# A change to a kernel

A Trainium2 kernel in Tile for eight cores. Each change is traced through the code before it is run; then its result is given, and at the end why.

## The inputs

From the reference program:

~~~python
D_MODEL = 1024
BATCH = 1
SEQ = 512
DEPTH = 2
N_MIXERS = 2
N_HEADS = 16
A_LATENT = 128
A_VHEAD = 64
IDX_HEADS = 8
IDX_DIM = 64
TOPK_MAX = 256
Q_BLOCK = 128
B_KV_HEADS = 2
B_HEAD_DIM = 64
WINDOW = 128
D_FF = ((8 * D_MODEL + 3 * 256 - 1) // (3 * 256)) * 256
REL_BUCKETS = 32
REL_MAX_DIST = 128
EPS = 1e-6
A_SIZES = [N_HEADS * A_LATENT, A_LATENT, IDX_HEADS * IDX_DIM, IDX_DIM, IDX_HEADS]
A_IN = sum(A_SIZES)
B_SIZES = [N_HEADS * B_HEAD_DIM, B_KV_HEADS * B_HEAD_DIM, B_KV_HEADS * B_HEAD_DIM]
B_IN = sum(B_SIZES)
N_A_LAYERS = (DEPTH + 1) // 2
N_B_LAYERS = DEPTH // 2
kernel_name = "hybrid_dsa_swa_sink_t5bias_swiglu"
_drawn_inputs = setup_float32
def setup_float32(seed: int = 0) -> dict:
    key = jax.random.key(0)
    ks = jax.random.split(key, 20)
    f = jnp.float32
    def w(k, shape, fan_in):
        return jax.random.normal(k, shape, f) * (fan_in ** -0.5)
    def gain(k, shape):
        return 1.0 + 0.02 * jax.random.normal(k, shape, f)
    return {
        "x": jax.random.normal(ks[0], (BATCH, SEQ, D_MODEL), f),
        "rel_bias": 0.5 * jax.random.normal(ks[1], (REL_BUCKETS, N_HEADS), f),
        "attn_norm": gain(ks[2], (DEPTH, D_MODEL)),
        "ffn_norm": gain(ks[3], (DEPTH, D_MODEL)),
        "final_norm": gain(ks[4], (D_MODEL,)),
        "a_w_in": w(ks[5], (N_A_LAYERS, D_MODEL, A_IN), D_MODEL),
        "a_latent_norm": gain(ks[6], (N_A_LAYERS, A_LATENT)),
        "a_w_uv": w(ks[7], (N_A_LAYERS, N_HEADS, A_LATENT, A_VHEAD), A_LATENT),
        "a_w_out": w(ks[8], (N_A_LAYERS, N_HEADS * A_VHEAD, D_MODEL), N_HEADS * A_VHEAD),
        "b_w_in": w(ks[9], (N_B_LAYERS, D_MODEL, B_IN), D_MODEL),
        "b_b_in": 0.02 * jax.random.normal(ks[10], (N_B_LAYERS, B_IN), f),
        "b_sinks": 0.5 * jax.random.normal(ks[11], (N_B_LAYERS, N_HEADS), f),
        "b_w_out": w(ks[12], (N_B_LAYERS, N_HEADS * B_HEAD_DIM, D_MODEL), N_HEADS * B_HEAD_DIM),
        "b_b_out": 0.02 * jax.random.normal(ks[13], (N_B_LAYERS, D_MODEL), f),
        "ffn_w_gate_up": w(ks[14], (DEPTH, D_MODEL, 2 * D_FF), D_MODEL),
        "ffn_w_down": w(ks[15], (DEPTH, D_FF, D_MODEL), D_FF),
    }
def setup_float32(seed=0):
    import zlib
    import numpy as np
    out = dict(_drawn_inputs(seed))
    spreads = {}
    factors = {'ffn_norm': 2.842,
     'final_norm': 8.289,
     'a_latent_norm': 6.796,
     'b_b_in': 21.914,
     'b_sinks': 31.51,
     'b_b_out': 18.451}
    for name, (base, spread) in spreads.items():
        noise = np.random.default_rng([zlib.crc32(name.encode()), seed]).standard_normal(out[name].shape)
        drawn = base * np.exp(spread * noise) if base else spread * noise
        out[name] = __import__('jax').numpy.asarray(drawn.astype(out[name].dtype))
    for name, factor in factors.items():
        out[name] = (out[name] * factor).astype(out[name].dtype)
    return out
def setup_inputs():
    return {k: jnp.asarray(v).astype(jnp.bfloat16) for k, v in setup_float32(0).items()}
~~~

## The kernel

This version passes the check below. Parts that the changes do not touch are left out, as marked.

~~~python
import ml_dtypes
import numpy as np
import concourse.bass as bass
from concourse import mybir
G8 = [list(range(8))]
BF = mybir.dt.bfloat16
F32 = mybir.dt.float32
AF = mybir.ActivationFunctionType
ALU = mybir.AluOpType
AX = mybir.AxisListType
NEG = -1e30
DFF_C = 352
EPS = 1e-6
ALL = ("core_a", "core_b", "hbm")
def input_shard_spec():
    return {
        "rel_bias": (None, ALL),
        "a_w_uv": (None, ALL, None, None),
        "a_w_out": (None, ALL, None),
        "b_sinks": (None, ALL),
        "b_w_out": (None, ALL, None),
        "ffn_w_down": (None, ALL, None),
    }
def _bucket(n):
    n = np.maximum(n, 0)
    nf = np.maximum(n, 16).astype(np.float32)
    large = 16 + (np.log(nf / np.float32(16)) / np.float32(np.log(8.0)) * np.float32(16)).astype(np.int32)
    large = np.minimum(large, 31)
    return np.where(n < 16, n, large)
def _consts():
    c = {}
    p = np.arange(128)
    eye = np.eye(128, dtype=np.float32)
    c["eyes"] = np.concatenate([eye, eye[::-1]], axis=1).astype(ml_dtypes.bfloat16)
    z = np.zeros((128, 208 + 128), np.float32)
    z[p, 96 + p % 16] = 1.0
    z[2 * ((p % 64) // 16) + p // 64, 208 + p] = 1.0
    c["sel"] = z
    for name, m, w0, blocks in (("cm1", 48, 128, {1: 0}), ("cm2", 64, 256, {2: 0, 3: 1})):
        cm = np.full((8, m, w0), NEG, np.float32)
        for core in range(8):
            for blk, x in blocks.items():
                w = 64 * (blk + 1)
                for hf in range(2):
                    for t in range(16):
                        tok = 128 * blk + 16 * core + t
                        s = hf * w + np.arange(w)
                        cm[core, 16 * (hf * 2 + x) + t, :w] = np.where(s <= tok, -1e-25 * s, NEG)
        c[name] = cm
    oh = np.zeros((33, 768), np.float32)
    x = np.arange(384)
    rel = 255 - x
    b = _bucket(rel)
    oh[b, x] = 1.0
    oh[31, :384] -= 1.0
    oh[32, :384] = (rel < 0)
    oh[b, 384 + x] += 1.0
    oh[32, 384:] = (rel < 0) | (rel >= 128)
    c["oh"] = oh.astype(ml_dtypes.bfloat16)
    return c
class Plan:
    LAT = 0.16
    def __init__(self, slots):
        self.eng = {}
        self.done = {}
        self.slots = {k: [0.0] * n for k, n in slots.items()}
        self.run_list = []
        self.fill = None
        self.slack = 0.02
    def add(self, gen, at=0.0, prio=None, first=None):
        self.run_list.append([gen, first, at, prio or (lambda: (0, 0))])
# ... lines 72 to 93 left out
    def _step(self, item, token):
        try:
            item[1] = item[0].send(token)
            item[1]["at"] = item[2]
        except StopIteration:
            self.run_list.remove(item)
    def go(self):
        for it in list(self.run_list):
# ... lines 102 to 105 left out
        while self.run_list:
# ... lines 107 to 115 left out
            if rq["pick"]:
                rq["eng"] = {rq["pick"]: rq["alt"][rq["pick"]]}
            if "PE" in rq["eng"] and self.fill:
                self.fill(t - self.eng.get("PE", 0.0))
            for e, d in rq["eng"].items():
                self.eng[e] = t + d
                end = max(end, t + d)
            if rq["dma"]:
                end = max(t + 0.55, self.eng.get("dma", 0.0)) + rq["dma"]
                self.eng["dma"] = end
                end += 0.3
            for tag in rq["alloc"]:
                s = self.slots[tag]
                k = min((v, k) for k, v in enumerate(s) if v is not None)[1]
                s[k] = None
                rq["held"].append((tag, k))
# ... lines 132 to 137 left out
            self._step(it, token)
def rq(eng, deps=(), alloc=(), held=None, free=(), sets=None, dma=0.0, alt=None, bias=None):
    return dict(eng=eng, deps=deps, alloc=list(alloc), held=[] if held is None else held, free=free, sets=sets, dma=dma, alt=alt, bias=bias or {})
def mm(n, cols=128):
    return n * max(0.035, 0.062 * cols / 128)
def act(cols):
    return (cols + 130) / 1200.0
def dve(cols):
    return (cols + 65) / 960.0
def kernel(tc, ins, outs):
    nc = tc.nc
    ins = {k: v[:] for k, v in ins.items()}
    pid = nc.partition_id()
    C = _consts()
    d_eyes = nc.inline_tensor(C["eyes"], name="c_eyes")
    d_sel = nc.inline_tensor(C["sel"], name="c_sel")
    d_cm1 = nc.inline_tensor(C["cm1"], name="c_cm1")
    d_cm2 = nc.inline_tensor(C["cm2"], name="c_cm2")
    d_oh = nc.inline_tensor(C["oh"], name="c_oh")
    line = nc.dram_tensor("bias_line", [2, 768], BF)
    with tc.sbuf_pool(name="w", bufs=1) as wp, tc.sbuf_pool(name="s", bufs=1) as sp, \
            tc.psum_pool(name="pbig", bufs=1) as pbig, tc.psum_pool(name="pfl", bufs=1) as pfl, tc.manual_schedule():
        def big(slot, shape, dt=F32):
            if isinstance(slot, tuple):
                slot = slot[1]
            return pbig.tile(shape, dt, name=f"big{slot}", tag=f"b{slot}")
        zf = sp.tile([128, 512], BF, name="zf")
        nc.vector.memset(zf[:], 0.0)
        flt = pfl.tile([128, 512], F32, name="flt")
        def keep_warm(n):
            for _ in range(n):
                nc.tensor.matmul(flt[:], lhsT=zf[:, 0:128], rhs=zf[:], start=True, stop=True)
        fpool = tc.sbuf_pool(name="f", bufs=1)
        fp = fpool.__enter__()
        nc.scalar.preload_act_table_set("natural_log_exp_and_others")
        kvh = pid // 4
        xrow = fp.tile([64, 1024], BF, name="xrow")
        xv = ins["x"][0].rearrange("(b r t) d -> b r t d", b=4, r=8)
        eyes = sp.tile([128, 256], BF, name="eyes")
        vec = fp.tile([16, 128], BF, name="vec")
        win = ins["a_w_in"][0].rearrange("(k p) f -> p k f", p=128)
        w_cq = fp.tile([128, 8, 712], BF, name="w_cq")
        rbx = fp.tile([33, 2], BF, name="rbx")
        oh = fp.tile([33, 768], BF, name="oh")
        self_ = sp.tile([128, 336], F32, name="self")
        latg = fp.tile([64, 128], BF, name="latg")
        cm1 = sp.tile([48, 128], F32, name="cm1")
        cm2 = sp.tile([64, 256], F32, name="cm2")
        w_q = wp.tile([128, 8, 256], BF, name="w_q")
        def load_cq(e, k):
            e.dma_start(out=w_cq[:, k:k + 2], in_=win[:, k:k + 2, 2048:2760])
        nc.gpsimd.dma_start(out=rbx[0:32, :], in_=ins["rel_bias"])
        nc.gpsimd.dma_start(out=oh[:], in_=d_oh[:])
        nc.scalar.dma_start(out=eyes[:], in_=d_eyes[:])
        for b in range(4):
            nc.sync.dma_start(out=xrow[16 * b:16 * b + 16, :], in_=xv[b, bass.ds(pid, 1)].rearrange("o t d -> (o t) d"))
        load_cq(nc.scalar, 0)
        nc.scalar.dma_start(out=vec[:], in_=ins["attn_norm"].rearrange("l (k p) -> (l k) p", p=128))
        load_cq(nc.sync, 2)
        load_cq(nc.scalar, 4)
        load_cq(nc.sync, 6)
        nc.gpsimd.dma_start(out=self_[:], in_=d_sel[:])
        nc.gpsimd.dma_start(out=latg[:], in_=ins["a_latent_norm"].to_broadcast([64, 128]))
        nc.sync.dma_start(out=w_q[:], in_=win[:, :, bass.ds(pid * 256, 256)])
        nc.sync.dma_start(out=cm1[:], in_=d_cm1[bass.ds(pid, 1)].rearrange("o p f -> (o p) f"))
        nc.sync.dma_start(out=cm2[:], in_=d_cm2[bass.ds(pid, 1)].rearrange("o p f -> (o p) f"))
        ident = eyes[:, 0:128]
        anti = eyes[:, 128:256]
        nc.vector.memset(rbx[32:33, :], NEG)
        ones = sp.tile([128, 128], BF, name="ones")
        nc.vector.memset(ones[:], 1.0)
        epsc = sp.tile([128, 1], F32, name="epsc")
        nc.vector.memset(epsc[:], EPS)
        vec2 = sp.tile([35, 128], BF, name="vec2")
        w_uv = wp.tile([128, 2, 64], BF, name="w_uv")
        w_ao = wp.tile([128, 1024], BF, name="w_ao")
        w_bq = wp.tile([128, 8, 128], BF, name="w_bq")
        w_bkv = wp.tile([128, 8, 128], BF, name="w_bkv")
        sinkb = sp.tile([128, 2], BF, name="sinkb")
        w_bo = wp.tile([128, 1024], BF, name="w_bo")
        w_gu = [wp.tile([128, 8, 2, 384], BF, name=f"w_gu{l}") for l in range(2)]
        w_dn = [wp.tile([128, 3, 1024], BF, name=f"w_dn{l}") for l in range(2)]
        bwin = ins["b_w_in"][0].rearrange("(k p) f -> p k f", p=128)
        kx = sp.tile([128, 8, 64], F32, name="kx")
        kvx = sp.tile([128, 4, 128], BF, name="kvx")
        kvtx = sp.tile([128, 8, 64], BF, name="kvtx")
        hx = sp.tile([128, 8, 8, 64], BF, name="hx")
        mx1 = sp.tile([128, 3, 128], BF, name="mx1")
        mx2 = sp.tile([128, 4, 256], BF, name="mx2")
        rsx = [[sp.tile([128, 8, 8, 16], BF, name=f"rsx{s}_{b}") for b in range(4)] for s in range(4)]
        agx = [[sp.tile([128, 8, 8, 16], BF, name=f"agx{s}_{b}") for b in range(4)] for s in range(3)]
        ox = sp.tile([128, 4, 1024], BF, name="ox")
        outsx = [kx[:], kvx[:], kvtx[:], hx[:], mx1[:], mx2[:], ox[:]] + [t[:] for r in rsx for t in r] + [t[:] for r in agx for t in r]
        NS = 6 + 16 + 12 + 4
        with tc.collective(replica_groups=G8, shared_outs=outsx, sems=NS) as cc:
            slot = [0]
            def send(dst, src, acq=None, **kw):
                s = cc.sems[slot[0]]
                slot[0] += 1
                inc = cc.remote_dma_broadcast_einops(dst, src, remote_sem=s, **kw)
                cc.wait_inc(s, inc, acquire=[dst if acq is None else acq])
            qbd = fp.tile([128, 3, 2, 4, 16], F32, name="qbd")
            nc.gpsimd.memset(qbd[:], 0.0)
            selw = fp.tile([128, 3, 208], F32, name="selw")
            nc.gpsimd.memset(selw[:], 0.0)
            nc.gpsimd.memset(vec2[:], 0.0)
            for l in range(2):
                nc.gpsimd.memset(w_gu[l][:, :, :, 352:384], 0.0)
            keep_warm(8)
            lsb = fp.tile([2, 768], BF, name="lsb")
            lps = [big(5 + v, [2, 384]) for v in range(2)]
            for v in range(2):
                nc.tensor.matmul(lps[v][:], lhsT=rbx[:], rhs=oh[:, 384 * v:384 * v + 384], start=True, stop=True)
            nc.scalar.copy(lsb[:, 0:384], lps[0][:])
            nc.vector.tensor_copy(lsb[:, 384:768], lps[1][:])
            nc.sync.dma_start(out=line[:], in_=lsb[:])
            hk = sp.tile([128, 2, 2, 256], BF, name="hk")
            hank = [hk[:, 0], hk[:, 1]]
            def load_hank():
                for v in range(2):
                    base = line[0:1, 384 * v:384 * v + 256]
                    nc.sync.dma_start(out=hk[:, v], in_=bass.AP(base.tensor, base.offset, [[1, 128], [768, 2], [1, 256]]))
            load_hank()
            xps = [big(i, [128, 4, 64], BF) for i in range(2)]
            for k in range(8):
                nc.tensor.transpose(xps[k // 4][:, k % 4, :], xrow[:, 128 * k:128 * k + 128], ident[0:64, 0:64])
            gps = big(2, [128, 16], BF)
            nc.tensor.transpose(gps[:], vec[:], ident[0:16, 0:16])
            keep_warm(1)
            gA = sp.tile([128, 16], F32, name="gA")
            nc.vector.tensor_copy(gA[:], gps[:])
            xg0 = fp.tile([128, 8, 64], F32, name="xg0")
            sq0 = fp.tile([128, 8, 64], BF, name="sq0")
            hh = fp.tile([128, 8, 64], BF, name="hh")
            hl = fp.tile([128, 8, 64], BF, name="hl")
            x0 = fp.tile([128, 8, 64], F32, name="x0")
            hv = [slice(0, 4), slice(4, 8)]
            for i in range(2):
                nc.scalar.activation(sq0[:, hv[i]], xps[i][:], AF.Square)
                nc.vector.tensor_tensor(out=xg0[:, hv[i]], in0=xps[i][:], in1=gA[:, hv[i]].unsqueeze(2).to_broadcast([128, 4, 64]), op=ALU.mult)
            rs0 = fp.tile([128, 64], F32, name="rs0")
            for i in range(2):
                nc.scalar.copy(hh[:, hv[i]], xg0[:, hv[i]])
                nc.vector.tensor_tensor(out=hl[:, hv[i]], in0=xg0[:, hv[i]], in1=hh[:, hv[i]], op=ALU.subtract)
            sm0 = big(2, [128, 512])
            ss0 = sm0[:, 0:64]
            for k in range(8):
                nc.tensor.matmul(ss0, lhsT=ones[:], rhs=sq0[:, k, :], start=(k == 0), stop=(k == 7))
            def rstd(out, ss, d):
                nc.scalar.activation(out, ss, AF.Ln, scale=1.0 / d, bias=epsc[0:ss.shape[0], 0:1])
                nc.scalar.activation(out, out, AF.Exp, scale=-0.5)
            rstd(rs0[:], ss0, 1024)
            for i in range(2):
                nc.scalar.copy(x0[:, hv[i]], xps[i][:])
            h0 = fp.tile([128, 8, 64], BF, name="h0")
            nc.vector.tensor_tensor(out=h0[:], in0=xg0[:], in1=rs0[:].unsqueeze(1).to_broadcast([128, 8, 64]), op=ALU.mult)
            kps = big(3, [72, 64])
            qps = [big(5, [128, 64])[:], big(6, [128, 64])[:], big(4, [128, 64])[:], big(2, [128, 64])[:]]
            keep_warm(3)
            for c in range(4):
                for i, h in enumerate((hh, hl)):
                    for k in (2 * c, 2 * c + 1):
                        st, en = (k == 0 and i == 0), (k == 7 and i == 1)
                        nc.tensor.matmul(kps[:], lhsT=w_cq[:, k, 640:712], rhs=h[:, k, :], start=st, stop=en)
                        for f in range(4):
                            nc.tensor.matmul(qps[f], lhsT=w_cq[:, k, 128 + 128 * f:256 + 128 * f], rhs=h[:, k, :], start=st, stop=en)
                if c < 2:
                    keep_warm(1)
            ki = fp.tile([128, 64], F32, name="ki")
            wT = fp.tile([8, 48], F32, name="wT")
            nc.vector.tensor_tensor(out=ki[0:64, :], in0=kps[0:64, :], in1=rs0[0:64, :], op=ALU.mult)
            nc.vector.tensor_tensor(out=ki[64:128, :], in0=kps[0:64, :], in1=rs0[0:64, :], op=ALU.mult)
            send(kx[:], ki[:], repeat="R p f -> S p R f")
            send(hx[:], h0[:], repeat="R p k t -> S p R k t")
            nc.scalar.copy(wT[:], kps[64:72, 16:64])
            for f in range(4):
                for par in range(2):
                    pp = slice(64 * par, 64 * par + 64)
                    e = nc.vector.tensor_copy if f < 2 else nc.scalar.copy
                    e(qbd[pp, :, par, f, :], qps[f][pp, 16:64].rearrange("p (g t) -> p g t", g=3))
            cps = big(4, [64, 128])
            for k in range(8):
                nc.tensor.matmul(cps[:], lhsT=h0[:, k, :], rhs=w_cq[:, k, 0:128], start=(k == 0), stop=(k == 7))
            wps2 = big(2, [128, 3, 16])
            nc.tensor.matmul(wps2[:].rearrange("p g t -> p (g t)"), lhsT=self_[0:8, 208:336], rhs=wT[:], start=True, stop=True)
            wtmp = fp.tile([128, 3, 16], F32, name="wtmp")
            nc.vector.tensor_tensor(out=wtmp[:], in0=wps2[:], in1=self_[:, 96:112].unsqueeze(1).to_broadcast([128, 3, 16]), op=ALU.mult)
            csq = fp.tile([64, 128], F32, name="csq")
            css = fp.tile([64, 1], F32, name="css")
            nc.scalar.activation(csq[:], cps[:], AF.Square, accum_out=css[:])
            crs = fp.tile([64, 1], F32, name="crs")
            rstd(crs[:], css[:], 128)
            nc.gpsimd.tensor_copy(selw[:, :, 96:112], wtmp[:])
            kv = fp.tile([64, 128], BF, name="kv")
            gkv = nc.vector.scalar_tensor_tensor(out=kv[:], in0=cps[:], scalar=crs[:, 0:1], in1=latg[:], op0=ALU.mult, op1=ALU.mult)
            sc1 = sp.tile([48, 128], F32, name="sc1")
            sc2 = sp.tile([64, 256], F32, name="sc2")
            rw = [fp.tile([128, 128 * (g + 2)], F32, name=f"rw{g}") for g in range(3)]
            fin = [None, None]
            def dots(bk, g, c0, n, eng):
                dps = big(bk, [128, 512])
                nb = n // 128
                nc.tensor.matmul(dps[:, 0:n].rearrange("p (b r t) -> p b r t", r=8, t=16), lhsT=qbd[:, g].rearrange("p a j t -> p (a j t)"),
                                 rhs=kx[:].rearrange("p r (b t) -> p b r t", b=4)[:, c0 // 128:c0 // 128 + nb], start=True, stop=True)
                if eng:
                    nc.scalar.activation(rw[g][:, c0:c0 + n], dps[:, 0:n], AF.Relu)
                else:
                    nc.vector.tensor_scalar(out=rw[g][:, c0:c0 + n], in0=dps[:, 0:n], scalar1=0.0, scalar2=None, op0=ALU.max)
            def headsum(sps, m, gs, xs):
                last = (gs[-1], 1)
                for g in gs:
                    n = 64 * (g + 2)
                    for hf_ in range(2):
                        x = xs[g] + hf_ * 2
                        nc.tensor.matmul(sps[:, 0:n], lhsT=selw[:, g, 96 - 16 * x:96 - 16 * x + m], rhs=rw[g][:, hf_ * n:hf_ * n + n], start=(g == gs[0] and hf_ == 0), stop=((g, hf_) == last))
            def topk(key, sc, m, w, rows, dst, nx):
                half = m - rows
                cost = (w + 66) / 960.0
                wk = [sp.tile([m, w], F32, name=f"wk{key}{i}") for i in range(2)]
                srt = sp.tile([m, 128], F32, name=f"srt{key}")
# ... lines 358 to 368 left out
                srt2 = sp.tile([rows, 128], F32, name=f"srt2{key}")
                nc.vector.tensor_copy(srt2[:], srt[half:m, :])
                t = yield rq({"DVE": 0.2}, [t])
                mrg = sp.tile([rows, 128], F32, name=f"mrg{key}")
# ... lines 373 to 378 left out
                msk = sp.tile([m, w], BF, name=f"msk{key}")
                nc.vector.tensor_scalar(out=msk[:], in0=sc[:], scalar1=thr[key][:, 0:1], scalar2=NEG, op0=ALU.is_lt, op1=ALU.mult)
                t = yield rq({"Pool": 0.1}, [t], dma=0.2 * nx, sets=f"mask{key}")
                send(dst[:], msk[:], repeat="R (x t) f -> S (R t) x f", sizes={"x": nx, "t": 16})
            thr = {1: sp.tile([48, 1], F32, name="thr1"), 2: sp.tile([64, 1], F32, name="thr2")}
            nc.gpsimd.memset(thr[1][:], 0.0)
            tk1 = topk(1, sc1, 48, 128, 16, mx1, 3)
            tk2 = topk(2, sc2, 64, 256, 32, mx2, 4)
# ... lines 387 to 397 left out
            kvt = fp.tile([128, 64], BF, name="kvt")
            nc.scalar.copy(kvt[:], kvps[:])
            send(kvtx[:], kvt[:], repeat="R p f -> S p R f")
            send(kvx[:], kv[:], repeat="R (b t) f -> S (R t) b f", sizes={"b": 4, "t": 16})
# ... lines 402 to 406 left out
            for b in range(4):
                t = sp.tile([128, 8, 16], F32, name=f"xT{b}")
                nc.gpsimd.tensor_copy(t[:], x0[:, :, 16 * b:16 * b + 16])
                xT.append(t)
            kvT = sp.tile([128, 512], BF, name="kvT")
            nc.gpsimd.tensor_copy(kvT[:].rearrange("p (b r t) -> p b r t", r=8, t=16), kvtx[:].rearrange("p r (b t) -> p b r t", b=4))
            fpool.__exit__(None, None, None)
            rpool = tc.sbuf_pool(name="r", bufs=4, reuse_waits="tile")
# ... lines 415 to 418 left out
            for b in range(4):
                qB[b] = sp.tile([128, 2, 128], BF, name=f"qB{b}")
                nc.gpsimd.memset(qB[b][:], 0.0)
            nc.vector.tensor_tensor(out=sc2[:], in0=sps2[:], in1=cm2[:], op=ALU.add)
            P = Plan({"big": 7})
            credit = [0.0]
            def fill(gap):
                credit[0] += max(gap, 0.0) * 0.58 / 0.263
                n = int(min(credit[0], gap / 0.28))
                credit[0] -= n
                keep_warm(n)
            P.fill = fill
            inflight = [gkv]
            def gated(out, in_, after=None):
                dma = nc.sync.dma_start(out=out, in_=in_)
                g = inflight[-2] if len(inflight) > 1 else inflight[0]
                if after is None:
                    g = gkv
                else:
                    inflight.append(dma)
                tc.add_manual_dep(dma.ins, g.ins.name, mybir.DependencyInfo(mybir.DependencyClass.Sync, mybir.DependencyReason.DATA), reason="pace the weight loads")
            def loads():
                def ffn_parts(l):
                    gv = ins["ffn_w_gate_up"][l].rearrange("(k p) f -> p k f", p=128)
                    for j in range(2):
                        for k in range(0, 8, 4):
                            yield w_gu[l][:, k:k + 4, j, 0:352], gv[:, k:k + 4, bass.ds(pid * 352 + j * 2816, 352)]
                    yield w_dn[l][:, 0:1], ins["ffn_w_down"][l, 0:128].rearrange("(j p) d -> p j d", p=128)
                    yield w_dn[l][:, 1:2], ins["ffn_w_down"][l, 128:256].rearrange("(j p) d -> p j d", p=128)
                    yield w_dn[l][0:96, 2], ins["ffn_w_down"][l, 256:352]
                yield rq({"SP": 0.1})
                smalls = [(vec2[0:16, :], ins["ffn_norm"].rearrange("l (k p) -> (l k) p", p=128)),
                          (vec2[16:24, :], ins["final_norm"].rearrange("(k p) -> k p", p=128)),
                          (vec2[24:32, :], ins["b_b_out"][0].rearrange("(k p) -> k p", p=128)),
                          (vec2[32:33, :], ins["b_b_in"][:, bass.ds(pid * 128, 128)]),
                          (vec2[33:34, 0:64], ins["b_b_in"][:, bass.ds(kvh * 64 + 1024, 64)]),
                          (vec2[34:35, 64:128], ins["b_b_in"][:, bass.ds(kvh * 64 + 1152, 64)]),
                          (sinkb[:], ins["b_sinks"].to_broadcast([128, 2])),
                          (w_uv[:], ins["a_w_uv"][0].rearrange("h r d -> r h d")), (w_ao[:], ins["a_w_out"][0])]
                parts = list(ffn_parts(0))
                for o, i in parts[0:2]:
# ... lines 460 to 462 left out
                parts = parts[2:]
                parts += [(w_bq[:], bwin[:, :, bass.ds(pid * 128, 128)]), (w_bkv[:, :, 0:64], bwin[:, :, bass.ds(kvh * 64 + 1024, 64)]),
                          (w_bkv[:, :, 64:128], bwin[:, :, bass.ds(kvh * 64 + 1152, 64)]), (w_bo[:], ins["b_w_out"][0])]
                parts += list(ffn_parts(1))
                t = 4.0
                for n, (o, i) in enumerate(parts):
                    t = yield rq({"SP": 1.5}, [t])
                    gated(o, i, 1)
            gB = sp.tile([128, 35], F32, name="gB")
            bqs = sp.tile([128, 1], F32, name="bqs")
            def small_gains():
                h = []
                t = yield rq({"PE": 0.1}, [3.0], alloc=["big"], held=h)
                ps = big(h[0], [128, 36], BF)
                nc.tensor.transpose(ps[:, 0:35], vec2[:], ident[0:35, 0:35])
                t = yield rq({"DVE": 0.25}, [t], free=[h], sets="gB")
                nc.vector.tensor_copy(gB[:], ps[:, 0:35])
                nc.vector.tensor_scalar(out=bqs[:], in0=gB[:, 32:33], scalar1=0.125, scalar2=None, op0=ALU.mult)
            def gain(i):
                return gA[:, 8 * i:8 * i + 8] if i < 2 else gB[:, 8 * i - 16:8 * i - 8]
            def either(n, deps, **kw):
                return rq({}, deps, alt={"ACT": act(n), "DVE": dve(n)}, **kw)
            def copy(r, out, in_):
                (nc.scalar.copy if r["pick"] == "ACT" else nc.vector.tensor_copy)(out, in_)
            def scatter(stage, b, yps, t, dn):
                a = rp.tile([128, 8, 8, 16], BF, name="a2a", tag="a2a")
                tt = [0, 0]
                for hf in range(2):
                    r = either(512, [t[hf]], free=[dn[hf:hf + 1]])
                    tt[hf] = yield r
                    copy(r, a[:, 4 * hf:4 * hf + 4], yps[hf][:])
                t = yield rq({"Pool": 0.1}, tt, dma=0.73)
                send(rsx[stage][b][:], a[:], rearrange="R p S d t -> S p R d t")
                return t
            def residual(stage, b, t, gidx, bias):
                if bias:
                    yield rq({"Pool": 0.3}, ["gB"])
                    nc.gpsimd.tensor_tensor(out=xT[b][:], in0=xT[b][:], in1=gain(5).unsqueeze(2).to_broadcast([128, 8, 16]), op=ALU.add)
                h = []
                r = rq({}, [t], alloc=["big"], held=h, alt={"PE": mm(8), "DVE": 1.25}, bias={"DVE": 0.5})
# ... lines 503 to 509 left out
                else:
                    acc_t = rp.tile([128, 8, 16], F32, name="acc", tag="acc")
# ... lines 512 to 514 left out
                x = sp.tile([128, 8, 16], F32, name=f"x{stage}_{b}")
# ... lines 516 to 518 left out
                sq = rp.tile([128, 8, 16], BF, name="sq", tag="sq")
                nc.scalar.activation(sq[:], x[:], AF.Square)
                t2 = yield rq({"Pool": 0.35}, [t, "gB"])
                xg = rp.tile([128, 8, 16], F32, name="xg", tag="xg")
                nc.gpsimd.tensor_tensor(out=xg[:], in0=x[:], in1=gain(gidx).unsqueeze(2).to_broadcast([128, 8, 16]), op=ALU.mult)
                t = yield rq({"PE": mm(1)}, [t1])
                nc.tensor.matmul(ps[:, 128:256], lhsT=ones[:], rhs=sq[:].rearrange("p k t -> p (k t)"), start=True, stop=True)
                t = yield rq({"DVE": 0.2}, [t], free=[h])
                ss = rp.tile([128, 16], F32, name="ss", tag="ss")
                nc.vector.tensor_reduce(out=ss[:], in_=ps[:, 128:256].rearrange("p (k t) -> p t k", k=8), axis=AX.X, op=ALU.add)
                t = yield rq({"ACT": 0.4}, [t])
                rs = rp.tile([128, 16], F32, name="rs", tag="rs")
# ... lines 531 to 533 left out
                hb = rp.tile([128, 8, 16], BF, name="hb", tag="hb")
                (nc.vector if r["pick"] == "DVE" else nc.gpsimd).tensor_tensor(out=hb[:], in0=xg[:], in1=rs[:].unsqueeze(1).to_broadcast([128, 8, 16]), op=ALU.mult)
                return hb, t
            def gather(stage, b, hb, t):
                t = yield rq({"Pool": 0.1}, [t], dma=0.73)
                send(agx[stage][b][:], hb[:], repeat="R p k t -> S p R k t")
                return t
            def softmax(lg, cols, t, cs):
                nm = rp.tile([128, 2], F32, name="nm", tag="nm")
                sm = rp.tile([128, 2], F32, name="sm_", tag="sm_")
                rc = rp.tile([128, 2], F32, name="rc", tag="rc")
                pr = [rp3.tile([128, 520], BF, name=f"pr{h}", tag=f"pr{h}") for h in range(2)]
                dg = [rp3.tile([128, 128], BF, name=f"dg{h}", tag=f"dg{h}") for h in range(2)]
                pt = [rp3.tile([128, 4, 128], BF, name=f"pt{h}", tag=f"pt{h}") for h in range(2)]
                n = cols.stop - cols.start
                tm, te, td, tt, tv = [0, 0], [0, 0], [0, 0], [0, 0], [0, 0]
                for h in range(2):
                    tm[h] = yield rq({"DVE": dve(n)}, [t[h]])
                    nc.vector.tensor_reduce(out=nm[:, h:h + 1], in_=lg[h][:, cols], axis=AX.X, op=ALU.max, negate=True)
                for h in range(2):
                    te[h] = yield rq({"ACT": act(n) + 0.1}, [tm[h]])
                    nc.scalar.activation(pr[h][:, cols], lg[h][:, cols], AF.Exp, bias=nm[:, h:h + 1], accum_out=sm[:, h:h + 1])
                for h in range(2):
# ... lines 557 to 562 left out
                    else:
                        nc.vector.tensor_scalar(out=dg[h][:], in0=ident, scalar1=rc[:, h:h + 1], scalar2=None, op0=ALU.mult)
                    tt[h] = yield rq({"PE": mm(len(cs))}, [td[h]])
                    for i, c in enumerate(cs):
                        nc.tensor.matmul(lg[h][:, 128 * i:128 * i + 128], lhsT=pr[h][:, c:c + 128], rhs=dg[h][:], start=True, stop=True)
                m = len(cs)
                for h in range(2):
                    src = lg[h][:, 0:128 * m].rearrange("p (c t) -> p c t", c=m)
                    r = either(128 * m, [tt[h]])
                    tv[h] = yield r
                    copy(r, pt[h][:, 0:m], src)
                return pt, tv
            def attn_a(b):
# ... lines 576 to 580 left out
                for h in range(2):
                    for k in range(8):
                        nc.tensor.matmul(qp[:, h, :].rearrange("p (r t) -> p r t", r=8), lhsT=w_q[:, k, 128 * h:128 * h + 128],
                                         rhs=hx[:, :, k, 16 * b:16 * b + 16], start=(k == 0), stop=(k == 7))
                t = yield rq({"ACT": act(256)}, [t], free=[hq])
                qT = sp.tile([128, 2, 128], BF, name=f"qT{b}")
# ... lines 587 to 590 left out
                lo = max(0, n - 256)
                tl[0] = yield rq({"PE": mm(2, n) + mm(1, 256)}, [t, "hank"] + ([f"mask{min(b, 2)}"] if b else []), alloc=["big", "big"], held=hl_)
                for h in range(2):
                    if h:
                        tl[1] = yield rq({"PE": mm(2, n) + mm(1, 256)}, [])
                    lg.append(big(hl_[h], [128, 512]))
                    nc.tensor.matmul(lg[h][:, 0:n], lhsT=qT[:, h, :], rhs=kvT[:, 0:n], start=True, stop=False)
                    nc.tensor.matmul(lg[h][:, lo:n], lhsT=anti, rhs=hank[0][:, h, 256 - (n - lo):256], start=False, stop=b == 0)
                    if b > 0:
                        m = mx1[:, 0:3:2, :] if b == 1 else mx2[:, b - 2:b + 1:2, 0:64 * nk]
                        nc.tensor.matmul(lg[h][:, 0:n].rearrange("p (x s) -> p x s", x=2), lhsT=ident, rhs=m, start=False, stop=True)
                pt, tv = yield from softmax(lg, slice(0, n), tl, [128 * j for j in range(nk)])
                oT = [rp3.tile([128, 128], BF, name=f"oT{h}", tag=f"oT{h}") for h in range(2)]
                to = [0, 0]
                for h in range(2):
# ... lines 606 to 609 left out
                    to[h] = yield r
                    copy(r, oT[h][:], lg[h][:, 0:128])
                t = yield rq({"PE": mm(2)}, to)
                for h in range(2):
                    nc.tensor.matmul(lg[0][64 * h:64 * h + 64, 256:384], lhsT=w_uv[:, h, :], rhs=oT[h][:], start=True, stop=True)
                r = either(128, [t], free=[hl_])
                t = yield r
                ov = rp3.tile([128, 128], BF, name="ov", tag="ov")
                copy(r, ov[:], lg[0][:, 256:384])
                dn = []
                t = yield rq({"PE": mm(16, 64)}, [t], alloc=["big", "big"], held=dn)
                yps = [big(dn[hf], [128, 4, 8, 16]) for hf in range(2)]
                for hf in range(2):
                    for d in range(8):
                        nc.tensor.matmul(yps[hf][:, :, d, :], lhsT=w_ao[:, 128 * d:128 * d + 128], rhs=ov[:, 64 * hf:64 * hf + 64].rearrange("p (s t) -> p s t", s=4), start=True, stop=True)
                return (yield from scatter(0, b, yps, [t, t], dn))
            def ffn(l, b, t):
# ... lines 627 to 637 left out
                th = rp3.tile([128, 3, 128], F32, name="th", tag="th")
                t1 = yield rq({"ACT": act(384)}, [tj[0]])
                nc.scalar.activation(th[:], ps[0][:], AF.Exp, scale=-1.0)
                for f in range(3):
# ... lines 642 to 652 left out
                    else:
                        t1 = yield rq({"DVE": dve(384)}, [t1])
                        nc.vector.tensor_tensor(out=th[:], in0=ps[0][:], in1=th[:], op=ALU.mult)
                t = yield rq({"DVE": dve(384)}, [t1, tj[1]], free=[hg])
                ac = rp3.tile([128, 3, 128], BF, name="ac", tag="ac")
                nc.vector.tensor_tensor(out=ac[:], in0=th[:], in1=ps[1][:], op=ALU.mult)
                dn = []
                ty = [0, 0]
# ... lines 661 to 669 left out
            def attn_b(b, t):
# ... lines 671 to 675 left out
                def proj(w, out):
                    for k in range(8):
                        nc.tensor.matmul(out.rearrange("p (r t) -> p r t", r=8), lhsT=w[:, k, :], rhs=ag[:, :, k, :], start=(k == 0), stop=(k == 7))
# ... lines 679 to 685 left out
                kB[b] = sp.tile([128, 128], BF, name=f"kB{b}")
                t3 = yield rq({"DVE": 0.2}, [tk_])
                vt = rp.tile([128, 128], BF, name="vt", tag="vt")
# ... lines 689 to 692 left out
                t3 = yield rq({"PE": 0.06}, [t2])
                nc.tensor.matmul(kp[:, 2, 0:64], lhsT=vt[64:128, :], rhs=ident[64:128, 64:128], start=True, stop=True)
                t3 = yield rq({"DVE": 0.15}, [t3], free=[hq], sets=f"kv{b}")
                vB[b] = sp.tile([128, 64], BF, name=f"vB{b}")
# ... lines 697 to 702 left out
                for h in range(2):
                    tl[h] = yield rq({"PE": mm(2 * len(kbs)) + 0.03}, [t1, t2] + ([f"kv{b - 1}"] if b else []), alloc=[] if h else ["big", "big"], held=hl_)
                    lg.append(big(hl_[h], [128, 512]))
                    for kb in kbs:
                        c0 = 128 * (kb - b + 1)
                        nc.tensor.matmul(lg[h][:, c0:c0 + 128], lhsT=qB[b][:, h, :], rhs=kB[kb][:], start=True, stop=False)
                        nc.tensor.matmul(lg[h][:, c0:c0 + 128], lhsT=anti, rhs=hank[1][:, h, c0:c0 + 128], start=False, stop=True)
                    nc.tensor.matmul(lg[h][:, 256:257], lhsT=ident, rhs=sinkb[:, h:h + 1], start=True, stop=True)
# ... lines 711 to 717 left out
                ov = rp3.tile([128, 128], BF, name="ov", tag="ov")
# ... lines 719 to 726 left out
            def final(b, h, t):
# ... lines 728 to 732 left out
                orow = rp.tile([128, 8, 8, 16], BF, name="orow", tag="a2a")[0:16].rearrange("p s d t -> p (s d t)")
# ... lines 734 to 762 left out
            def rank(b):
                return lambda: (stage[b], b)
# ... lines 765 to 776 left out
~~~

## The check

Each version is built for the chip and then run in the instruction-level simulator with its race detector on. The run must end, and the outputs must be finite and agree with the reference within bounds. A version can fail by a data race, a semaphore race, a deadlock, NaN or inf, wrong values, a read of memory that it has not written, or a refusal by the build. The simulator fills memory that was never written with NaN and refuses most reads of bytes that still belong to an earlier tile. Tile gives a tile its slot at its first write; tiles of one tag take their slots in the order in which the code first writes them, while other ready work may be reordered; a deadlock over slots is found when the kernel is built.

## Change 1, to the kernel above

~~~diff
--- before.py
+++ after.py
@@ -32,9 +32,9 @@
     p = np.arange(128)
     eye = np.eye(128, dtype=np.float32)
     c["eyes"] = np.concatenate([eye, eye[::-1]], axis=1).astype(ml_dtypes.bfloat16)
-    z = np.zeros((128, 208 + 128), np.float32)
-    z[p, 96 + p % 16] = 1.0
-    z[2 * ((p % 64) // 16) + p // 64, 208 + p] = 1.0
+    z = np.zeros((128, 16 + 128), np.float32)
+    z[p, p % 16] = 1.0
+    z[2 * ((p % 64) // 16) + p // 64, 16 + p] = 1.0
     c["sel"] = z
     for name, m, w0, blocks in (("cm1", 48, 128, {1: 0}), ("cm2", 64, 256, {2: 0, 3: 1})):
         cm = np.full((8, m, w0), NEG, np.float32)
@@ -176,29 +176,31 @@
         eyes = sp.tile([128, 256], BF, name="eyes")
         vec = fp.tile([16, 128], BF, name="vec")
         win = ins["a_w_in"][0].rearrange("(k p) f -> p k f", p=128)
-        w_cq = fp.tile([128, 8, 712], BF, name="w_cq")
+        w_lat = fp.tile([128, 8, 128], BF, name="w_lat")
+        w_ki = fp.tile([128, 8, 72], BF, name="w_ki")
+        w_qi = [fp.tile([128, 2, 512], BF, name=f"w_qi{c}") for c in range(4)]
         rbx = fp.tile([33, 2], BF, name="rbx")
         oh = fp.tile([33, 768], BF, name="oh")
-        self_ = sp.tile([128, 336], F32, name="self")
+        self_ = sp.tile([128, 144], F32, name="self")
         latg = fp.tile([64, 128], BF, name="latg")
         cm1 = sp.tile([48, 128], F32, name="cm1")
         cm2 = sp.tile([64, 256], F32, name="cm2")
         w_q = wp.tile([128, 8, 256], BF, name="w_q")
-        def load_cq(e, k):
-            e.dma_start(out=w_cq[:, k:k + 2], in_=win[:, k:k + 2, 2048:2760])
+        def load_qi(e, c):
+            e.dma_start(out=w_qi[c][:], in_=win[:, 2 * c:2 * c + 2, 2176:2688])
         nc.gpsimd.dma_start(out=rbx[0:32, :], in_=ins["rel_bias"])
         nc.gpsimd.dma_start(out=oh[:], in_=d_oh[:])
         nc.scalar.dma_start(out=eyes[:], in_=d_eyes[:])
-        for b in range(4):
-            nc.sync.dma_start(out=xrow[16 * b:16 * b + 16, :], in_=xv[b, bass.ds(pid, 1)].rearrange("o t d -> (o t) d"))
-        load_cq(nc.scalar, 0)
+        nc.scalar.dma_start(out=w_ki[:], in_=win[:, :, 2688:2760])
         nc.scalar.dma_start(out=vec[:], in_=ins["attn_norm"].rearrange("l (k p) -> (l k) p", p=128))
-        load_cq(nc.sync, 2)
-        load_cq(nc.scalar, 4)
-        load_cq(nc.sync, 6)
-        nc.gpsimd.dma_start(out=self_[:], in_=d_sel[:])
+        nc.sync.dma_start(out=xrow[:].rearrange("(b t) d -> b t d", b=4), in_=xv[:, bass.ds(pid, 1)].rearrange("b o t d -> b (o t) d"))
+        load_qi(nc.scalar, 0)
+        load_qi(nc.sync, 1)
+        load_qi(nc.scalar, 2)
+        load_qi(nc.sync, 3)
+        nc.sync.dma_start(out=w_lat[:], in_=win[:, :, 2048:2176])
         nc.gpsimd.dma_start(out=latg[:], in_=ins["a_latent_norm"].to_broadcast([64, 128]))
-        nc.sync.dma_start(out=w_q[:], in_=win[:, :, bass.ds(pid * 256, 256)])
+        nc.sync.dma_start(out=self_[:], in_=d_sel[:])
         nc.sync.dma_start(out=cm1[:], in_=d_cm1[bass.ds(pid, 1)].rearrange("o p f -> (o p) f"))
         nc.sync.dma_start(out=cm2[:], in_=d_cm2[bass.ds(pid, 1)].rearrange("o p f -> (o p) f"))
         ident = eyes[:, 0:128]
@@ -237,33 +239,22 @@
                 inc = cc.remote_dma_broadcast_einops(dst, src, remote_sem=s, **kw)
                 cc.wait_inc(s, inc, acquire=[dst if acq is None else acq])
             qbd = fp.tile([128, 3, 2, 4, 16], F32, name="qbd")
-            nc.gpsimd.memset(qbd[:], 0.0)
+            nc.vector.memset(qbd[:], 0.0)
             selw = fp.tile([128, 3, 208], F32, name="selw")
-            nc.gpsimd.memset(selw[:], 0.0)
+            nc.vector.memset(selw[:], 0.0)
             nc.gpsimd.memset(vec2[:], 0.0)
             for l in range(2):
                 nc.gpsimd.memset(w_gu[l][:, :, :, 352:384], 0.0)
             keep_warm(8)
-            lsb = fp.tile([2, 768], BF, name="lsb")
-            lps = [big(5 + v, [2, 384]) for v in range(2)]
-            for v in range(2):
-                nc.tensor.matmul(lps[v][:], lhsT=rbx[:], rhs=oh[:, 384 * v:384 * v + 384], start=True, stop=True)
-            nc.scalar.copy(lsb[:, 0:384], lps[0][:])
-            nc.vector.tensor_copy(lsb[:, 384:768], lps[1][:])
-            nc.sync.dma_start(out=line[:], in_=lsb[:])
-            hk = sp.tile([128, 2, 2, 256], BF, name="hk")
-            hank = [hk[:, 0], hk[:, 1]]
-            def load_hank():
-                for v in range(2):
-                    base = line[0:1, 384 * v:384 * v + 256]
-                    nc.sync.dma_start(out=hk[:, v], in_=bass.AP(base.tensor, base.offset, [[1, 128], [768, 2], [1, 256]]))
-            load_hank()
             xps = [big(i, [128, 4, 64], BF) for i in range(2)]
             for k in range(8):
                 nc.tensor.transpose(xps[k // 4][:, k % 4, :], xrow[:, 128 * k:128 * k + 128], ident[0:64, 0:64])
             gps = big(2, [128, 16], BF)
             nc.tensor.transpose(gps[:], vec[:], ident[0:16, 0:16])
-            keep_warm(1)
+            lsb = fp.tile([2, 768], BF, name="lsb")
+            lps = [big(5 + v, [2, 384]) for v in range(2)]
+            for v in range(2):
+                nc.tensor.matmul(lps[v][:], lhsT=rbx[:], rhs=oh[:, 384 * v:384 * v + 384], start=True, stop=True)
             gA = sp.tile([128, 16], F32, name="gA")
             nc.vector.tensor_copy(gA[:], gps[:])
             xg0 = fp.tile([128, 8, 64], F32, name="xg0")
@@ -287,41 +278,54 @@
                 nc.scalar.activation(out, ss, AF.Ln, scale=1.0 / d, bias=epsc[0:ss.shape[0], 0:1])
                 nc.scalar.activation(out, out, AF.Exp, scale=-0.5)
             rstd(rs0[:], ss0, 1024)
-            for i in range(2):
-                nc.scalar.copy(x0[:, hv[i]], xps[i][:])
-            h0 = fp.tile([128, 8, 64], BF, name="h0")
-            nc.vector.tensor_tensor(out=h0[:], in0=xg0[:], in1=rs0[:].unsqueeze(1).to_broadcast([128, 8, 64]), op=ALU.mult)
+            nc.scalar.copy(lsb[:, 0:384], lps[0][:])
+            nc.scalar.copy(lsb[:, 384:768], lps[1][:])
+            nc.sync.dma_start(out=line[:], in_=lsb[:])
             kps = big(3, [72, 64])
-            qps = [big(5, [128, 64])[:], big(6, [128, 64])[:], big(4, [128, 64])[:], big(2, [128, 64])[:]]
-            keep_warm(3)
-            for c in range(4):
-                for i, h in enumerate((hh, hl)):
-                    for k in (2 * c, 2 * c + 1):
-                        st, en = (k == 0 and i == 0), (k == 7 and i == 1)
-                        nc.tensor.matmul(kps[:], lhsT=w_cq[:, k, 640:712], rhs=h[:, k, :], start=st, stop=en)
-                        for f in range(4):
-                            nc.tensor.matmul(qps[f], lhsT=w_cq[:, k, 128 + 128 * f:256 + 128 * f], rhs=h[:, k, :], start=st, stop=en)
-                if c < 2:
-                    keep_warm(1)
+            keep_warm(2)
+            for i, h in enumerate((hh, hl)):
+                for k in range(8):
+                    nc.tensor.matmul(kps[:], lhsT=w_ki[:, k, :], rhs=h[:, k, :], start=(k == 0 and i == 0), stop=(k == 7 and i == 1))
             ki = fp.tile([128, 64], F32, name="ki")
             wT = fp.tile([8, 48], F32, name="wT")
             nc.vector.tensor_tensor(out=ki[0:64, :], in0=kps[0:64, :], in1=rs0[0:64, :], op=ALU.mult)
-            nc.vector.tensor_tensor(out=ki[64:128, :], in0=kps[0:64, :], in1=rs0[0:64, :], op=ALU.mult)
+            gki = nc.vector.tensor_tensor(out=ki[64:128, :], in0=kps[0:64, :], in1=rs0[0:64, :], op=ALU.mult)
             send(kx[:], ki[:], repeat="R p f -> S p R f")
+            h0 = fp.tile([128, 8, 64], BF, name="h0")
+            nc.vector.tensor_tensor(out=h0[:], in0=xg0[:], in1=rs0[:].unsqueeze(1).to_broadcast([128, 8, 64]), op=ALU.mult)
             send(hx[:], h0[:], repeat="R p k t -> S p R k t")
             nc.scalar.copy(wT[:], kps[64:72, 16:64])
+            for i in range(2):
+                nc.scalar.copy(x0[:, hv[i]], xps[i][:])
+            def after(dma, g):
+                tc.add_manual_dep(dma.ins, g.ins.name, mybir.DependencyInfo(mybir.DependencyClass.Sync, mybir.DependencyReason.DATA), reason="order the loads")
+            after(nc.sync.dma_start(out=w_q[:], in_=win[:, :, bass.ds(pid * 256, 256)]), gki)
+            hk = sp.tile([128, 2, 2, 256], BF, name="hk")
+            hank = [hk[:, 0], hk[:, 1]]
+            for v in range(2):
+                base = line[0:1, 384 * v:384 * v + 256]
+                nc.sync.dma_start(out=hk[:, v], in_=bass.AP(base.tensor, base.offset, [[1, 128], [768, 2], [1, 256]]))
+            qps = [big(4, [128, 48])[:], big(2, [128, 48])[:], big(5, [128, 48])[:], big(6, [128, 48])[:]]
+            for c in range(4):
+                for i, h in enumerate((hh, hl)):
+                    for k in range(2):
+                        st, en = (c == 0 and k == 0 and i == 0), (c == 3 and k == 1 and i == 1)
+                        for f in range(4):
+                            nc.tensor.matmul(qps[f], lhsT=w_qi[c][:, k, 128 * f:128 * f + 128], rhs=h[:, 2 * c + k, 16:64], start=st, stop=en)
+                if c < 3:
+                    keep_warm(1)
             for f in range(4):
                 for par in range(2):
                     pp = slice(64 * par, 64 * par + 64)
                     e = nc.vector.tensor_copy if f < 2 else nc.scalar.copy
-                    e(qbd[pp, :, par, f, :], qps[f][pp, 16:64].rearrange("p (g t) -> p g t", g=3))
+                    e(qbd[pp, :, par, f, :], qps[f][pp, :].rearrange("p (g t) -> p g t", g=3))
             cps = big(4, [64, 128])
             for k in range(8):
-                nc.tensor.matmul(cps[:], lhsT=h0[:, k, :], rhs=w_cq[:, k, 0:128], start=(k == 0), stop=(k == 7))
+                nc.tensor.matmul(cps[:], lhsT=h0[:, k, :], rhs=w_lat[:, k, :], start=(k == 0), stop=(k == 7))
             wps2 = big(2, [128, 3, 16])
-            nc.tensor.matmul(wps2[:].rearrange("p g t -> p (g t)"), lhsT=self_[0:8, 208:336], rhs=wT[:], start=True, stop=True)
+            nc.tensor.matmul(wps2[:].rearrange("p g t -> p (g t)"), lhsT=self_[0:8, 16:144], rhs=wT[:], start=True, stop=True)
             wtmp = fp.tile([128, 3, 16], F32, name="wtmp")
-            nc.vector.tensor_tensor(out=wtmp[:], in0=wps2[:], in1=self_[:, 96:112].unsqueeze(1).to_broadcast([128, 3, 16]), op=ALU.mult)
+            nc.vector.tensor_tensor(out=wtmp[:], in0=wps2[:], in1=self_[:, 0:16].unsqueeze(1).to_broadcast([128, 3, 16]), op=ALU.mult)
             csq = fp.tile([64, 128], F32, name="csq")
             css = fp.tile([64, 1], F32, name="css")
             nc.scalar.activation(csq[:], cps[:], AF.Square, accum_out=css[:])
~~~

### Trace

1. Hunks in order.
- `_consts`: `c["sel"]` shrinks from 336 to 144 columns; the index bases 96 and 208 become 0 and 16.
- Loads: `w_cq` splits into `w_lat`, `w_ki` and `w_qi[0..3]`. `self_` becomes [128, 144]. The four `xrow` DMAs become one with a split partition axis. `w_q` leaves this place, and `self_` moves to the sync queue.
- `qbd` and `selw` memsets move from GpSimd to Vector. The `lps` matmuls (banks 5, 6) move behind the transposes, and `load_hank` goes.
- Projections: the `lsb` copies, `x0`, `h0`, `w_q` and `hk` move. `kps` (bank 3) gets its own loop. `qps` becomes [128, 48] in banks 4, 2, 5, 6. `after` and `gki` are new names.
- `cps`, `wps2` and `wtmp` read the new operands.

2. Column offsets. `A_SIZES` is 2048, 128, 512, 64, 8, so the segments start at 0, 2048, 2176, 2688 and 2752, and end at 2760. `w_lat` takes 2048:2176, `w_qi[c]` takes 2176:2688, and `w_ki` takes 2688:2760, which is 72 columns. The old slices `128 + 128 * f` and `640:712` of a block based at 2048 give the same columns. `w_qi[c][:, k]` holds row block 2c+k: c=0 gives 0, 1; c=1 gives 2, 3; c=3 gives 6, 7. The moving operand is `h[:, 2 * c + k, 16:64]`, so the blocks pair correctly.

3. Bytes. `w_cq` was 8·712·2 = 11392. The new tiles are 2048 + 1152 + 4·2048 = 11392. `self_` loses 768. Space does not grow.

4. Selection constants. `z[p, p % 16]` stands at columns 0..15 and is read as `self_[:, 0:16]`. The second table stands at 16..143 and is read as `self_[0:8, 16:144]`. Its row index is 2·((p%64)//16) + p//64, at most 7, so eight rows suffice. `selw[:, :, 96:112]` still receives `wtmp`, with zeros around it from the Vector memset. The GpSimd copy into `selw` comes after that memset in the code and overlaps it, so Tile draws the edge.

5. Does any accumulation group lose its sum? `kps` starts at k=0, i=0 and stops at k=7, i=1, over 16 matmuls in bank 3 alone. Each `qps[f]` starts at c=0, i=0, k=0 and stops at c=3, i=1, k=1, again 16 matmuls, each in a bank of its own. The Trainium skill's PSUM page says `first_mm` clears a whole bank on the written quadrants. `keep_warm` starts only in `flt`, which belongs to another pool and holds the eighth bank. No group is cleared midway.

6. Slot order under `tc.manual_schedule()`. Bank 2 carries `gps`, `sm0`, `qps[1]`, `wps2`. `gps` is read by `gA`, `sm0` by `rstd`, `qps[1]` by the Vector copies, each before the next tile's first write. Bank 4 carries `qps[0]`, then `cps`; the Vector `qbd` copies come between. Banks 5 and 6 carry `lps`, then `qps[2]` and `qps[3]`; the two scalar `lsb` copies come between and, for their data, need only the `lps` matmuls. Banks 0 and 1 keep `xps` until the later `x0` copies, and no new tile is taken there before them. No slot wait points backward in the code.

7. Can the new sync-queue wait close a cycle? `w_q` waits for `gki`, which needs `kps` and `rs0`, and these need `w_ki` (scalar queue) and `xrow` (sync queue, issued earlier). The `line` store ahead of it needs the `lsb` copies, which need `rbx` and `oh` from GpSimd. Nothing upstream of `gki` is issued on sync after the `w_q` load; `w_lat` and `self_` precede it. The argument order of `add_manual_dep` matches that in `gated`. `gated` has its own parameter `after`, which shadows the function harmlessly.

8. `hk` reads `line` after the store. The DMA page says one queue does not order a read after a write, so an edge is required. Store and loads name the same tensor, through `line[:]` and `base.tensor`, and Tile generates semaphores from overlapping accesses. The `w_q` load between them removes no edge. `hank` keeps its name for `attn_a` and `attn_b`.

9. Moved reads. `h0` is written before `send(hx...)` and before `cps`. `x0` is written before the GpSimd copies into `xT`. `wT` is read from `kps[64:72, 16:64]` while bank 3 is live. The order of sends remains `kx`, then `hx`, so the `cc.sems` indices stay equal. `qps[f][pp, :]` has 48 columns, split as g=3 by 16, matching `qbd[pp, :, par, f, :]`.

10. The `xrow` load. The destination is `xrow[:].rearrange("(b t) d -> b t d", b=4)`: [16 rows, 4], [1 row, 16], [1, 1024]. The source is `xv[:, bass.ds(pid, 1)]` as b, t, d with equal shape. Row 16b+t receives token 128b + 16·pid + t, which is what the four DMAs wrote; b=0 fills partitions 0..15 and b=3 fills 48..63. Does the second dimension step partitions? It does, and the DMA page warns that a non-leading dimension stepping whole partitions builds and runs but lands inside the first partition's row on the chip. Read literally, partitions 1..15 and their like would stay NaN and the transposes would read them.

11. Against that, 16·row is exactly sixteen times row, so (b, t) is one uniform run of 64 partitions and folds back to [row, 64], [1, 1024]. The warned example `(k p) f -> p k f` cannot fold. An access pattern's flat indexing also names the intended partitions, and the check is run in the simulator. Whether the fold happens before descriptors are made is not shown, so the risk stays open.

12. Left out: other readers of `w_cq`, `self_` or `load_hank` could stand in the unprinted lines 387-397 and 402-406; nothing printed points to one.

13. Weighing. Arithmetic, banks, waits and names all close. The riskiest access is the split-partition `xrow` destination, which would leave partitions unwritten if taken literally; the uniform 64-row run is what closes it. The forecast is a pass, with that risk carried.

Verdict before the run: it passes the check (chance of passing: 64 in 100).

### Result

The version read memory that it had not written, or went out of bounds.

~~~text
concourse.bass_interp.WorkerFailure: Worker process crashed during simulation: 1 (exit code 1), 2 (exit code 1), 3 (exit code 1), 4 (exit code 1), 5 (exit code 1), 6 (exit code 1), 7 (exit code 1), 8 (exit code 1)
Worker 1 raised ValueError: xrow_122: access pattern [[16384, 4], [1, 16384]] at element offset 0, with 2-byte elements, spans bytes [0, 32768) of each partition, counted from the tensor's first byte there, but the tensor's bytes there are [0, 2048). On trn2 a run past the end does not wrap into the next partition: it lands on whatever is allocated after the tensor in the same one. Keep the access inside the tensor, or allocate one tensor that covers the whole range
(The other workers' errors are in this exception's `raised`, and on stderr.)
~~~

## Why change 1 failed

Another version passed the same check. Against the failing version:

~~~diff
--- before.py
+++ after.py
@@ -193,7 +193,8 @@
         nc.scalar.dma_start(out=eyes[:], in_=d_eyes[:])
         nc.scalar.dma_start(out=w_ki[:], in_=win[:, :, 2688:2760])
         nc.scalar.dma_start(out=vec[:], in_=ins["attn_norm"].rearrange("l (k p) -> (l k) p", p=128))
-        nc.sync.dma_start(out=xrow[:].rearrange("(b t) d -> b t d", b=4), in_=xv[:, bass.ds(pid, 1)].rearrange("b o t d -> b (o t) d"))
+        for b in range(4):
+            nc.sync.dma_start(out=xrow[16 * b:16 * b + 16, :], in_=xv[b, bass.ds(pid, 1)].rearrange("o t d -> (o t) d"))
         load_qi(nc.scalar, 0)
         load_qi(nc.sync, 1)
         load_qi(nc.scalar, 2)
~~~

The fault is the destination of the merged load: `nc.sync.dma_start(out=xrow[:].rearrange("(b t) d -> b t d", b=4), ...)`. `xrow` is `[64, 1024]` in BF, so a row is 1024 elements, 2048 bytes per partition.

The view puts `b` in dim 0 and `t` in dim 1. Dim 0 then steps 16 rows, 16 · 1024 = 16384 elements, count 4. Dims `t` and `d` are contiguous and merge to `[1, 16384]`. That is the message's `[[16384, 4], [1, 16384]]`. Only dim 0 selects partitions, so each of the 4 entries runs 16384 · 2 = 32768 bytes along one partition whose tensor bytes are [0, 2048). The checker raises on it.

The deciding rule stands in the message and in the Trainium skill's DMA page: an SBUF-side pattern that runs past the end of its tensor inside a partition does not wrap into the next partition. The page also warns of the view as written, whose later dimension steps whole partitions.

The repair's loop `for b in range(4):` with `xrow[16 * b:16 * b + 16, :]` makes dim 0 step one row over 16 partitions, and each run is one 1024-element row. This cures the fault.

The load would go wrong on trn2 too: the skill reports, measured on trn2, that such data lands in unrelated SBUF bytes. Here it would also leave most rows of `xrow` unwritten. This kernel was not run on a chip.

The trace in hindsight. Step 10 found the line and cited the right page. Its statement that row 16b+t receives its token, with "b=0 fills partitions 0..15", was false for this access: only partitions 0, 16, 32 and 48 are addressed. Step 11 then excused it: "(b, t) is one uniform run of 64 partitions and folds back to [row, 64], [1, 1024]". That fold was assumed. The dimensions that merged were `t` and `d`, since 16 rows of 1024 elements are also one contiguous run; the merge removes the row step instead of joining `b` and `t`. The printed shape `[64, 1024]` and `b=4` give the 16384-element run directly.

Step 11 also leaned on "flat indexing also names the intended partitions". The SBUF page says the chip does not follow that reading for engine operands, the DMA page says the same of a DMA, and the simulator enforced it here. That the warned example "cannot fold" closed nothing, because the page grants no exception for uniform runs.

Step 13 repeated the fold as what closes the access, although step 11 had left it open. Step 10's literal reading, unwritten partitions, was the right direction; the bounds check stopped the run before any such read.

To carry over. When several loads are merged into one DMA by splitting an SBUF tile's partition axis with `rearrange`, write out the [step, count] pairs: only dim 0 may cross partitions, and each partition's run must stay inside the tile's row. Do the blocking on the DRAM side or with separate DMAs.
